# A change to a kernel

A Trainium2 kernel in Tile. Each change is traced through the code before it is run; then its result is given, and at the end why.

## The inputs

From the reference program:

~~~python
D_MODEL = 1024
BATCH = 1
SEQ = 256
DEPTH = 1
PLE_DIM = 256
EPS = 1e-6
SSD_HEADS = 16
SSD_HEAD_DIM = 64
SSD_INNER = SSD_HEADS * SSD_HEAD_DIM
SSD_GROUPS = 2
SSD_STATE = 64
SSD_CONV = 4
SSD_CHUNK = 128
SSD_CONV_CH = SSD_INNER + 2 * SSD_GROUPS * SSD_STATE
ATT_HEADS = 16
ATT_HEAD_DIM = 64
ATT_INNER = ATT_HEADS * ATT_HEAD_DIM
MOBA_BLOCK = 256
MOBA_TOPK = 3
MOBA_QCHUNK = 16
ROPE_THETA = 10000.0
IN_SPLITS = (SSD_INNER, SSD_CONV_CH, SSD_HEADS, ATT_INNER, ATT_INNER, ATT_INNER, D_MODEL, D_MODEL)
IN_WIDTH = 7440
N_GROUPS = 4
EXPERTS_PER_GROUP = 8
TOPK_IN_GROUP = 2
D_EXPERT = 256
kernel_name = "hybrid_ssd_moba_hiermoe_block"
~~~

The reference program's inputs, by name, type and shape:

~~~text
x: float32 [1, 256, 1024]
p: float32 [1, 1, 256, 256]
positions: int32 [1, 256]
attn_norm_w: float32 [1, 1024]
w_in: float32 [1, 1024, 7440]
conv_w: float32 [1, 4, 1280]
conv_b: float32 [1, 1280]
dt_bias: float32 [1, 16]
a_log: float32 [1, 16]
d_skip: float32 [1, 16]
ssd_norm_w: float32 [1, 1024]
w_ssd_out: float32 [1, 1024, 1024]
w_attn_out: float32 [1, 1024, 1024]
w_out: float32 [1, 1024, 1024]
moe_norm_w: float32 [1, 1024]
w_router_group: float32 [1, 1024, 4]
b_router_group: float32 [1, 4]
w_router_expert: float32 [1, 1024, 32]
b_router_expert: float32 [1, 32]
w_exp_gate: float32 [1, 4, 8, 1024, 256]
w_exp_up: float32 [1, 4, 8, 1024, 256]
w_exp_down: float32 [1, 4, 8, 256, 1024]
ple_norm_w: float32 [1, 1024]
w_ple: float32 [1, 256, 1024]
w_ple_gate: float32 [1, 1024, 1024]
final_norm_w: float32 [1024]
~~~

## The kernel

This version passes the check below. Parts that the changes do not touch are left out, as marked.

~~~python
from collections import deque
import numpy as np
import concourse.bass as bass
import concourse.tile as tile
from concourse import mybir
from concourse.bass import ds
F32 = mybir.dt.float32
F32R = mybir.dt.float32r
BF16 = mybir.dt.bfloat16
I32 = mybir.dt.int32
U32 = mybir.dt.uint32
AF = mybir.ActivationFunctionType
OP = mybir.AluOpType
AX = mybir.AxisListType
ET = mybir.EngineType
PSUM = bass.MemoryType.PSUM
DRAM = bass.MemoryType.DRAM
P = 128
D = 1024
S = 256
NT = S // P
NK = D // P
NE = 32
CAP = 32
NROUND = S // CAP
MAXOV = 16
EPS = 1e-6
NPAGE = 23
NQUART = 6
BIG = -1.0e30
MAGIC = 12582912.0
IN_CHUNKS = (
    [("bc", 2048, 256), ("x0", 1024, 512), ("x1", 1536, 512)]
    + [("t0", 2304, 464)]
    + [(f"t{i}", 2304 + 464 + 448 * (i - 1), 448) for i in range(1, 6)]
    + [("t6", 5008, 384)]
    + [("z0", 0, 512), ("z1", 512, 512)]
    + [("gs0", 5392, 512), ("gs1", 5904, 512), ("ga0", 6416, 512), ("ga1", 6928, 512)]
)
CST = {}
_o = 0
for _n, _w in (("ident", 128), ("tris", 128), ("ones", 128), ("slot1", 32), ("io32", 32), ("gid", 32), ("io16", 16),
               ("eid", 1), ("r32", 8)):
    CST[_n] = (_o, _w)
    _o += _w
CSTW = _o
CSA = {}
_o = 0
for _n, _w in (("triu", 128), ("zero", 128), ("cmask", 128), ("invf", 32)):
    CSA[_n] = (_o, _w)
    _o += _w
CSAW = _o
PAR = {}
_o = 0
for _n, _w in (("cw", 40), ("cb", 10), ("anw", 8), ("snw", 8), ("mnw", 8), ("pnw", 8), ("dskip", 8), ("alog", 16),
               ("dtb", 16), ("br", 36)):
    PAR[_n] = (_o, _w)
    _o += _w
PARW = _o
def two_over_pi_parts():
    from fractions import Fraction
    two_pi = Fraction("6.28318530717958647692528676655900576839433879875021164194988918461563281257241799725606965")
    r = 1 / two_pi
    parts = []
    e = -2
    for _ in range(6):
        q = Fraction(2) ** (e - 11)
        n = r // q
        parts.append(float(n * q))
        r -= n * q
        e -= 11
    return parts
def split_row_blocks(w, cols):
    out = []
    for c0, cw in cols:
        for h in range(2):
            out.append(w[h * 512:(h + 1) * 512, c0:c0 + cw].reshape(4, P, cw).transpose(1, 0, 2).reshape(-1))
    return np.concatenate(out)
def feature_cols(v):
    return v.reshape(-1, P).T
def lay_out(a):
# ... lines 82 to 85 left out
    def put(n, v):
        m, d = (CST, c) if n in CST else (CSA, ca)
        d[:, m[n][0]:m[n][0] + m[n][1]] = v
    put("ident", np.eye(P))
    put("triu", i[:, None] <= i[None, :])
    put("tris", i[:, None] < i[None, :])
# ... lines 92 to 98 left out
    put("eid", i[:, None])
    put("r32", CAP * np.arange(1, 9))
    f = lambda n: np.asarray(a[n])[0]
    par = np.concatenate([
        np.concatenate([feature_cols(f("conv_w")[t]) for t in range(4)], axis=1),
        feature_cols(f("conv_b")),
        feature_cols(f("attn_norm_w")),
        feature_cols(f("ssd_norm_w")),
        f("moe_norm_w").reshape(P, NK),
        feature_cols(f("ple_norm_w")),
        feature_cols(np.repeat(f("d_skip"), 64)),
        np.broadcast_to(f("a_log"), (P, 16)),
        np.broadcast_to(f("dt_bias"), (P, 16)),
        np.broadcast_to(np.concatenate([f("b_router_group"), f("b_router_expert")]), (P, 36)),
    ], axis=1)
    wr = np.concatenate([f("w_router_group"), f("w_router_expert")], axis=1)
    return {
        "cst": c,
        "csa": ca,
        "par": np.ascontiguousarray(par),
        "x": np.asarray(a["x"])[0],
        "p": np.asarray(a["p"])[0, 0],
        "pos": np.ascontiguousarray(np.asarray(a["positions"])[0].reshape(NT, P).T),
        "fnw": np.asarray(a["final_norm_w"])[None],
        "wr": wr.reshape(P, NK, 36),
        "w_in": split_row_blocks(f("w_in"), [(c0, cw) for _, c0, cw in IN_CHUNKS]),
        "w_so": split_row_blocks(f("w_ssd_out"), half),
        "w_ao": split_row_blocks(f("w_attn_out"), half),
        "w_o": split_row_blocks(f("w_out"), half),
        "w_pg": split_row_blocks(f("w_ple_gate"), half),
        "w_ple": f("w_ple"),
        "w_g": f("w_exp_gate").reshape(NE, D, 256),
        "w_u": f("w_exp_up").reshape(NE, D, 256),
        "w_d": f("w_exp_down").reshape(NE, 256, D),
    }
def build(tc, nc, A, out):
    from contextlib import ExitStack
    with ExitStack() as ctx:
        ctx.enter_context(tc.manual_schedule(engines={ET.SP}))
        emit(ctx, tc, nc, A, out)
def emit(ctx, tc, nc, A, out):
    V, SC, PE, G, SP = nc.vector, nc.scalar, nc.tensor, nc.gpsimd, nc.sync
    kp = ctx.enter_context(tc.tile_pool(name="keep", bufs=1))
    sm = ctx.enter_context(tc.tile_pool(name="small", bufs=2))
    pgp = ctx.enter_context(tc.tile_pool(name="pages", bufs=NPAGE))
    qp = ctx.enter_context(tc.tile_pool(name="quarter", bufs=NQUART))
    psp = ctx.enter_context(tc.tile_pool(name="psum", bufs=1, space=PSUM))
    drp = ctx.enter_context(tc.tile_pool(name="dram", bufs=1, space=DRAM))
    def pg(shape, name, dt=F32):
        return pgp.tile([P] + shape, dt, tag="pg", name=name)
    def qt(shape, name, dt=F32):
        return qp.tile([P] + shape, dt, tag="qt", name=name)
    def acc(shape, name):
        return psp.tile([P] + shape, F32, tag="acc", name=name, bufs=2)
    def ps1(shape, name, parts=P, dt=F32):
        return psp.tile([parts] + shape, dt, tag="s", name=name, bufs=2)
    def ps2(shape, name, parts=P, dt=F32):
        return psp.tile([parts] + shape, dt, tag="pt", name=name, bufs=1)
    def ps3(shape, name, parts=P):
        return psp.tile([parts] + shape, F32, tag="o", name=name, bufs=1)
    mm = lambda o, l, r, start, stop: PE.matmul(o, l, r, start=start, stop=stop, skip_group_check=True)
    cst = kp.tile([P, CSTW], F32, name="cst")
    par = kp.tile([P, PARW], F32, name="par")
    C = lambda n: cst[:, CST[n][0]:CST[n][0] + CST[n][1]]
    R = lambda n: par[:, PAR[n][0]:PAR[n][0] + PAR[n][1]]
    x_sb = pg([NT, D], "x_sb")
    early = pg([2048], "early")
    E_ = lambda n: early[:, CSA[n][0]:CSA[n][0] + CSA[n][1]]
    eo = [CSAW]
    def et(shape, parts=P):
        n = int(np.prod(shape))
        a = early[0:parts, eo[0]:eo[0] + n]
        eo[0] += n
        assert eo[0] <= 2048
        if len(shape) == 1:
            return a
        names = "abcd"[:len(shape)]
        return a.rearrange(f"p ({' '.join(names)}) -> p {' '.join(names)}", **dict(zip(names, shape)))
    SP.dma_start(x_sb[:, 0, :], A["x"][0:P, :])
    SP.dma_start(par, A["par"])
    SP.dma_start(x_sb[:, 1, :], A["x"][P:2 * P, :])
    SP.dma_start(cst, A["cst"])
    ident = C("ident")
    blocks = []
    off = 0
    for n, c0, cw in IN_CHUNKS:
        for h in range(2):
            blocks.append((n, h, "w_in", off, cw))
            off += P * 4 * cw
    for src in ("w_so", "w_ao"):
        for c in range(2):
            for h in range(2):
                blocks.append((f"{src}{c}", h, src, (c * 2 + h) * P * 2048, 512))
# ... lines 192 to 195 left out
    def w_load(b):
        n, h, src, off, cw = blocks[b]
        t = pg([4, cw], f"wr{b}")
        raws[b] = t
        ap = bass.AP(tensor=A[src].tensor, offset=A[src].offset + off, ap=[[4 * cw, P], [1, 4 * cw]])
        SP.dma_start(t.rearrange("p k c -> p (k c)"), ap)
    def split(hi, lo, src, pieces):
        n = src.shape[1]
        st = n // pieces
        for i in range(pieces):
            s = slice(i * st, (i + 1) * st)
            SC.copy(hi[:, s], src[:, s])
            V.tensor_tensor(lo[:, s], src[:, s], hi[:, s].bitcast(F32), op=OP.subtract)
    def w_split(b):
        cw = blocks[b][4]
        hi, lo = pg([4, cw], f"wh{b}", F32R), pg([4, cw], f"wl{b}", F32R)
        his[b], los[b] = hi, lo
        split(hi, lo, raws.pop(b), 4 if b < 2 else 2)
    w_load(0)
    w_load(1)
    pos_i = kp.tile([P, NT], I32, name="pos_i")
    SP.dma_start(pos_i, A["pos"])
    SP.dma_start(early[:, 0:CSAW], A["csa"])
    mhalf = kp.tile([P, 4], F32, name="mhalf")
    G.memset(mhalf, -0.5)
    def rms_inv(ss, n, scale, eps, name):
        v = sm.tile([P, n], F32, name="v" + name, tag="rv")
        r = sm.tile([P, n], F32, name="r" + name, tag="rr")
        V.tensor_scalar(v, ss, scale, eps, op0=OP.mult, op1=OP.add)
        G.tensor_tensor(r, v, mhalf[:, 0:n], op=OP.pow)
        return r
    hT_hi, hT_lo = pg([NK, S], "hT_hi", F32R), pg([NK, S], "hT_lo", F32R)
    xn = pg([NT, D], "xn")
    for t in range(NT):
        ss = sm.tile([P, 1], F32, name=f"ss{t}", tag="ss")
        if t == 0:
            SC.activation(xn[:, t, :], x_sb[:, t, :], AF.Square, accum_out=ss)
        else:
            V.scalar_tensor_tensor(xn[:, t, :], x_sb[:, t, :], 1.0, x_sb[:, t, :], op0=OP.mult, op1=OP.mult,
                                   accum_out=ss)
        inv = rms_inv(ss, 1, 1.0 / D, EPS, f"a{t}")
        V.tensor_scalar(xn[:, t, :], x_sb[:, t, :], inv, None, op0=OP.mult)
        for j in range(2):
            pt = ps1([4, P], f"hTp{t}{j}")
            for k4 in range(4):
                k = 4 * j + k4
                ts_ = slice(t * P, (t + 1) * P)
                PE.transpose(pt[:, k4, :], xn[:, t, k * P:(k + 1) * P], ident)
                SC.activation(hT_hi[:, k, ts_], pt[:, k4, :], AF.Copy, scale=R("anw")[:, k:k + 1])
                V.scalar_tensor_tensor(hT_lo[:, k, ts_], pt[:, k4, :], R("anw")[:, k:k + 1],
                                       hT_hi[:, k, ts_].bitcast(F32), op0=OP.mult, op1=OP.subtract)
    xn = None
    cwh = et([50])
    V.tensor_scalar(cwh, par[:, 0:50], 0.5, None, op0=OP.mult)
    CW = lambda tap, f: cwh[:, tap * 10 + f:tap * 10 + f + 1]
    CB = lambda f: cwh[:, 40 + f:41 + f]
    trig = {}
    def emit_trig():
        W2 = NT * 32
        posf = sm.tile([P, NT], F32, name="posf", tag="posf")
        V.tensor_copy(posf, pos_i)
        ang = sm.tile([P, W2], F32, name="ang", tag="ang")
        for t in range(NT):
            V.tensor_scalar(ang[:, t * 32:(t + 1) * 32], E_("invf"), posf[:, t:t + 1], None, op0=OP.mult)
        a1 = sm.tile([P, W2], F32R, name="ang1", tag="ang1")
        V.tensor_copy(a1, ang)
        a2 = sm.tile([P, W2], F32, name="ang2", tag="ang2")
        V.tensor_tensor(a2, ang, a1.bitcast(F32), op=OP.subtract)
        fr = et([W2])
        pr = sm.tile([P, W2], F32, name="pr", tag="pr")
        rd = sm.tile([P, W2], F32, name="rd", tag="rd")
        first = True
        parts = two_over_pi_parts()
        for part in parts:
            for src in (a1.bitcast(F32), a2):
                V.tensor_scalar(pr, src, part, None, op0=OP.mult)
                V.tensor_scalar(rd, pr, MAGIC, MAGIC, op0=OP.add, op1=OP.subtract)
                if first:
                    V.tensor_tensor(fr, pr, rd, op=OP.subtract)
                    first = False
                else:
                    V.tensor_tensor(pr, pr, rd, op=OP.subtract)
                    V.tensor_tensor(fr, fr, pr, op=OP.add)
        cs = et([NT, 64])
        sn = et([NT, 64])
        for dst, sh in ((cs, 0.25), (sn, 0.0)):
            q = sm.tile([P, W2], F32, name=f"q{sh}", tag="pr")
            r2 = sm.tile([P, W2], F32, name=f"rq{sh}", tag="rd")
            V.tensor_scalar(q, fr, sh, None, op0=OP.add)
            V.tensor_scalar(r2, q, MAGIC, MAGIC, op0=OP.add, op1=OP.subtract)
            V.tensor_tensor(q, q, r2, op=OP.subtract)
            V.tensor_scalar(q, q, 0.4999999, -0.4999999, op0=OP.min, op1=OP.max)
            SC.activation(dst[:, :, 32:64], q.rearrange("p (t f) -> p t f", t=NT), AF.Sin, scale=2.0 * np.pi)
        V.tensor_copy(cs[:, :, 0:32], cs[:, :, 32:64])
        V.tensor_scalar(sn[:, :, 0:32], sn[:, :, 32:64], -1.0, None, op0=OP.mult)
        trig["cs"], trig["sn"] = cs, sn
    emit_trig()
    T = {}
    def fm_chunk(b0, nf, rhs_hi, rhs_lo, name):
        ps = acc([nf, S], "ps_" + name)
        for h in range(2):
            ensure(b0 + h)
            hi, lo = his[b0 + h], los[b0 + h]
            for k4 in range(4):
                k = 4 * h + k4
                for f in range(nf):
                    fs = slice(f * P, (f + 1) * P)
                    st = k == 0 and f % 2 == 0
                    mm(ps[:, f, :], hi[:, k4, fs], rhs_hi[:, k, :], st, False)
                    mm(ps[:, f, :], hi[:, k4, fs], rhs_lo[:, k, :], False, False)
                    mm(ps[:, f, :], lo[:, k4, fs], rhs_hi[:, k, :], False, k == NK - 1)
                yield
            his.pop(b0 + h), los.pop(b0 + h)
        T[name] = ps
    def tm_chunk(b0, cw, name):
        ps = acc([NT, 512], "ps_" + name)
        for h in range(2):
            ensure(b0 + h)
            hi, lo = his[b0 + h], los[b0 + h]
            for k4 in range(4):
                k = 4 * h + k4
                for t in range(NT):
                    ts_ = slice(t * P, (t + 1) * P)
                    o = ps[:, t, 0:cw]
                    mm(o, hT_hi[:, k, ts_], hi[:, k4, :], k == 0, False)
                    mm(o, hT_hi[:, k, ts_], lo[:, k4, :], False, False)
                    mm(o, hT_lo[:, k, ts_], hi[:, k4, :], False, k == NK - 1)
                yield
            his.pop(b0 + h), los.pop(b0 + h)
        T[name] = ps
    loaded, splitted = [2], [0]
    def ensure(b):
        while splitted[0] <= min(b + 1, len(blocks) - 1):
            while loaded[0] <= min(splitted[0] + 1, len(blocks) - 1):
                w_load(loaded[0])
                loaded[0] += 1
            w_split(splitted[0])
            splitted[0] += 1
    def conv_silu(ps, raw, u, f0, nf, name):
        SC.copy(raw, ps)
        for f in range(nf):
            SC.activation(u[:, f, :], ps[:, f, :], AF.Identity, scale=CW(3, f0 + f), bias=CB(f0 + f))
        for f in range(nf):
            for d in (1, 2, 3):
                V.scalar_tensor_tensor(u[:, f, d:S], raw[:, f, 0:S - d], CW(3 - d, f0 + f), u[:, f, d:S],
                                       op0=OP.mult, op1=OP.add)
        SC.activation(raw, u, AF.Tanh)
        V.scalar_tensor_tensor(u, raw, 1.0, u, op0=OP.add, op1=OP.mult)
    def ev_bc():
        ssd_s = pg([4, 512], "ssd_s")
        T["ssd_s"] = ssd_s
        raw = ssd_s[:, 0].rearrange("p (f s) -> p f s", f=2)
        T["bc"] = ssd_s[:, 1].rearrange("p (f s) -> p f s", f=2)
        conv_silu(T.pop("ps_bc"), raw, T["bc"], 8, 2, "bc")
    def ev_x(c):
        if c == 0:
            T["xraw"] = pg([NK, S], "xraw")
            T["xs"] = pg([NK, S], "xsT")
        s = slice(4 * c, 4 * c + 4)
        conv_silu(T.pop(f"ps_x{c}"), T["xraw"][:, s], T["xs"][:, s], 4 * c, 4, f"x{c}")
        if c == 1:
            T.pop("xraw")
    def ev_t(i):
        ps = T.pop(f"ps_t{i}")
        cw = IN_CHUNKS[3 + i][2]
        a = 0
        if i == 0:
            V.tensor_tensor(T["dtv"], ps[:, :, 0:16], R("dtb")[:, None, :].to_broadcast([P, NT, 16]), op=OP.add)
            a = 16
        g = 448 * i
        while a < cw:
            w = g // D
            if w not in T:
                T[w] = pg([NT, D], f"qkv{w}")
            n = min(cw - a, D - g % D)
            SC.copy(T[w][:, :, g % D:g % D + n], ps[:, :, a:a + n])
            a += n
            g += n
    def ev_z(c):
        ps = T.pop(f"ps_z{c}")
        if c == 0:
            T["gz"] = pg([NK, S], "gz")
        g = T["gz"][:, 4 * c:4 * c + 4]
        SC.activation(g, ps, AF.Tanh, scale=0.5)
        V.scalar_tensor_tensor(g, g, 1.0, ps, op0=OP.add, op1=OP.mult)
    def ev_g(n, c):
        ps = T.pop(f"ps_{n}{c}")
        if c == 0:
            T["t" + n] = pg([NK, S], "t" + n)
        SC.activation(T["t" + n][:, 4 * c:4 * c + 4], ps, AF.Tanh, scale=0.5)
# ... lines 386 to 408 left out
    def ssd():
# ... lines 410 to 428 left out
        scr = drp.tile([16, NT, P], F32, name="scr")
        SC.dma_start(scr, acT)
        LT = []
# ... lines 432 to 445 left out
        pb = ps2([P], "btok")
        PE.transpose(pb, bc[:, 0, 0:P], ident)
        btok = et([P])
        SC.copy(btok, pb)
# ... lines 450 to 452 left out
        for c in range(NT):
            for j in range(2):
                px = ps1([4, P], f"xtok{c}{j}")
                for f in range(4):
                    PE.transpose(px[:, f, :], xs[:, 4 * j + f, c * P:(c + 1) * P], ident)
                V.tensor_tensor(Xdt[:, c, 512 * j:512 * j + 512].rearrange("p (h d) -> p h d", d=64),
                                px.rearrange("p f (a d) -> p (f a) d", d=64),
                                dt[:, c, 8 * j:8 * j + 8, None].to_broadcast([P, 8, 64]), op=OP.mult)
                yield
        XC = pg([NT, D], "XC")
# ... lines 463 to 506 left out
    def ssd_norm():
# ... lines 508 to 518 left out
        sc_ = sm.tile([P, 4], F32, name="ssqc", bufs=1)
# ... lines 520 to 524 left out
        for j in range(4):
            PE.transpose(pib[:, j, :], inv[:, j:j + 1].to_broadcast([P, P]), ident)
        hi, lo = pg([NK, S], "yn_hi", F32R), pg([NK, S], "yn_lo", F32R)
        for f in range(NK):
# ... lines 529 to 537 left out
    def rope(w):
        src = T.pop(w)
        dst = pg([NK, S], f"rT{w}")
        for t in range(NT):
            xv = src[:, t, :].rearrange("p (h d) -> p h d", d=64)
            tt = pg([2, 16, 64], f"ro{w}{t}")
            t1, t2 = tt[:, 0], tt[:, 1]
            cs = trig["cs"][:, t, None, :].to_broadcast([P, 16, 64])
            V.tensor_tensor(t1, xv, cs, op=OP.mult)
            for a in range(2):
                sn = trig["sn"][:, t, None, 32 * a:32 * a + 32].to_broadcast([P, 16, 32])
                V.tensor_tensor(t2[:, :, 32 * a:32 * a + 32], xv[:, :, 32 - 32 * a:64 - 32 * a], sn, op=OP.mult)
            V.tensor_tensor(t1, t1, t2, op=OP.add)
            yield
            t1f = t1.rearrange("p h d -> p (h d)")
            for j in range(2):
                pt = ps2([4, P], f"rt{w}{t}{j}")
                for f in range(4):
                    PE.transpose(pt[:, f, :], t1f[:, (4 * j + f) * P:(4 * j + f + 1) * P], ident)
                SC.copy(dst[:, 4 * j:4 * j + 4, t * P:(t + 1) * P], pt)
                yield
        T[f"r{w}"] = dst
    cm0 = E_("cmask")
    cm1 = early[:, CSA["zero"][0]:CSA["zero"][0] + 256]
    def attention():
        qT, kT, v = T.pop("r0"), T.pop("r1"), T.pop(2)
        OT_hi, OT_lo = pg([NK, S], "OT_hi", F32R), pg([NK, S], "OT_lo", F32R)
        H = 16
        pexp, ptT, po = {}, {}, {}
        def scores(h):
# ... lines 568 to 571 left out
            m = sm.tile([P, 2], F32, name=f"m{h}", tag="m", bufs=3)
# ... lines 573 to 575 left out
            nm = sm.tile([P, 2], F32, name=f"nm{h}", tag="nm", bufs=3)
            V.tensor_scalar(nm, m, -0.125, None, op0=OP.mult)
            e = qt([3 * P], f"e{h}")
            su = sm.tile([P, 2], F32, name=f"su{h}", tag="su", bufs=3)
# ... lines 580 to 585 left out
        def trans(h):
            e = pexp.pop(h)
            pt = ps2([3, P], f"eT{h}")
            for j in range(3):
                PE.transpose(pt[:, j, :], e[:, j * P:(j + 1) * P], ident)
            t = qt([3, P], f"eTs{h}")
            (SC.copy if h % 2 else V.tensor_copy)(t, pt)
            ptT[h] = t
        def pv(f):
            o = ps3([S], f"o{f}")
            for j in range(2):
                for hh in range(2):
                    h = 2 * f + hh
                    t = ptT[h].rearrange("p a b -> p (a b)")
                    r = (0, S) if j == 0 else (S, 3 * P)
                    mm(o[64 * hh:64 * hh + 64, j * P:S], v[:, j, 64 * h:64 * h + 64], t[:, r[0]:r[1]], j == 0, j == 1)
            for hh in range(2):
                ptT.pop(2 * f + hh)
            SC.copy(OT_hi[:, f, :], o)
            V.tensor_tensor(OT_lo[:, f, :], o, OT_hi[:, f, :].bitcast(F32), op=OP.subtract)
        for h in range(H + 3):
            if h < H:
                scores(h)
                yield
            if 0 <= h - 1 < H:
                trans(h - 1)
                yield
            if h >= 3 and h % 2:
                pv((h - 3) // 2)
                yield
        T["OT_hi"], T["OT_lo"] = OT_hi, OT_lo
    EW = {}
    nload = [0]
    def expert_load():
        i = nload[0]
        if i >= 3 * NE:
            return
        nload[0] += 1
        q, r = divmod(i, 12)
        e, w = 4 * q + r % 4, "gud"[r // 4]
        if w == "d":
            t = pg([2, D], f"wd{e}")
            SP.dma_start(t, A["w_d"][e].rearrange("(p c) d -> p c d", c=2))
        else:
            t = pg([NK, 256], f"w{w}{e}")
            SP.dma_start(t, A["w_" + w][e].rearrange("(p k) f -> p k f", k=NK))
        EW[w, e] = t
    sides = deque()
    def step(n=1):
        for _ in range(n):
            while sides:
                try:
                    next(sides[0])
                    break
                except StopIteration:
                    sides.popleft()
    step_no = [0]
    PRE = {}
    def run(gen, rate=1):
        for _ in gen:
            step(rate)
            step_no[0] += 1
            for _ in range(PRE.get(step_no[0], 0)):
                expert_load()
    b = 0
    T["dtv"] = kp.tile([P, NT, 16], F32, name="dtv")
    for n, c0, cw in IN_CHUNKS:
        if n[0] == "t":
            run(tm_chunk(b, cw, "ps_" + n))
        else:
            run(fm_chunk(b, cw // P, hT_hi, hT_lo, "ps_" + n))
        b += 2
        if n == "bc":
            ev_bc()
        elif n[0] == "x":
            ev_x(int(n[1]))
        elif n[0] == "t":
            ev_t(int(n[1:]))
            if n == "t0":
                sides.append(ssd())
            if n == "t2":
                sides.append(rope(0))
            if n == "t4":
                sides.append(rope(1))
            if n == "t6":
                sides.append(attention())
        elif n[0] == "z":
            ev_z(int(n[1]))
            if n == "z1":
                sides.appendleft(ssd_norm())
        else:
            ev_g(n[:2], int(n[2]))
    hT_hi = hT_lo = None
    for c in range(2):
        run(fm_chunk(b, 4, T["yn_hi"], T["yn_lo"], f"ps_so{c}"))
        b += 2
        s = slice(4 * c, 4 * c + 4)
        V.scalar_tensor_tensor(T["tgs"][:, s], T["tgs"][:, s], 1.0, T.pop(f"ps_so{c}"), op0=OP.add, op1=OP.mult)
    T.pop("yn_hi"), T.pop("yn_lo")
    while sides:
        step()
    mT_hi, mT_lo = pg([NK, S], "mT_hi", F32R), pg([NK, S], "mT_lo", F32R)
    for c in range(2):
        run(fm_chunk(b, 4, T["OT_hi"], T["OT_lo"], f"ps_ao{c}"))
        b += 2
        s = slice(4 * c, 4 * c + 4)
        ta, ts_ = T["tga"], T["tgs"]
        V.scalar_tensor_tensor(ta[:, s], ta[:, s], 1.0, T.pop(f"ps_ao{c}"), op0=OP.add, op1=OP.mult)
        V.tensor_tensor(ta[:, s], ta[:, s], ts_[:, s], op=OP.add)
        SC.copy(mT_hi[:, s], ta[:, s])
        V.tensor_tensor(mT_lo[:, s], ta[:, s], mT_hi[:, s].bitcast(F32), op=OP.subtract)
    for n in ("tga", "tgs", "OT_hi", "OT_lo"):
        T.pop(n)
    wrw = qt([NK, 64], "wrw")
    G.memset(wrw, 0.0)
    SP.dma_start(wrw[:, :, 0:36], A["wr"])
    V.tensor_tensor(wrw[:, :, 0:36], wrw[:, :, 0:36], R("mnw")[:, :, None].to_broadcast([P, NK, 36]), op=OP.mult)
    pso = [acc([D], f"pso{t}") for t in range(NT)]
    def out_proj():
        for h in range(2):
            for c in range(2):
                bb = b + 2 * h + c
                ensure(bb)
                hi, lo = his[bb], los[bb]
                for t in range(NT):
                    for k4 in range(4):
# ... lines 712 to 722 left out
    trisb = kp.tile([P, P], BF16, name="trisb")
    G.tensor_copy(trisb, C("tris"))
    onesb = kp.tile([P, P], BF16, name="onesb")
    G.memset(onesb, 1.0)
    lg = kp.tile([P, NT, 40], F32, name="lg")
    G.memset(lg[:, :, 4:8], BIG)
    mk = kp.tile([P, NT, NE], BF16, name="mk")
    comb = kp.tile([P, NT, NE], F32, name="comb")
    rk1 = kp.tile([P, NT, NE], F32, name="rk1")
    xmT = pg([NK, S], "xmT")
    h2_hi, h2_lo = pg([NT, D], "h2_hi", F32R), pg([NT, D], "h2_lo", F32R)
    def tn(shape, name, dt=F32):
        return sm.tile([P] + shape, dt, name=name, tag=name.rstrip("01"), bufs=2)
    later = []
    for t in range(NT):
# ... lines 738 to 744 left out
        for j in range(2):
            pt = ps1([4, P], f"xmT{t}{j}")
            for k4 in range(4):
                PE.transpose(pt[:, k4, :], x_sb[:, t, 4 * j + k4::NK], ident)
            (SC.copy if j else V.tensor_copy)(xmT[:, 4 * j:4 * j + 4, ts_], pt)
        for k in range(NK):
            mm(plg, xmT[:, k, ts_], wrw[:, k, :], k == 0, k == NK - 1)
# ... lines 752 to 792 left out
        later.append(combine)
    xmT = pso = None
    def gather(dst, rhs_of, n, name):
        for j in range(2):
            pgt = acc([4, n], f"gat{name}{j}")
            for k4 in range(4):
                k = 4 * j + k4
                for t in range(NT):
                    for i, src in enumerate((h2_hi, h2_lo)):
                        st = t == 0 and i == 0 and (k4 * n) % 512 == 0
                        mm(pgt[:, k4, :], src[:, t, k::NK], rhs_of(t), st, t == NT - 1 and i == 1)
            for k4 in range(4):
                k = 4 * j + k4
                if k % 2:
                    SC.activation(dst[:, k, :], pgt[:, k4, :], AF.Copy, scale=R("mnw")[:, k:k + 1])
                else:
                    V.tensor_scalar(dst[:, k, :], pgt[:, k4, :], R("mnw")[:, k:k + 1], None, op0=OP.mult)
    def hidden(pgu, n, name):
        hq = qt([512], "hq" + name)
        hd = hq[:, 0:256]
        SC.activation(hd[0:n], pgu[:, 0:256], AF.Tanh, scale=0.5)
        V.scalar_tensor_tensor(hd[0:n], hd[0:n], 1.0, pgu[:, 0:256], op0=OP.add, op1=OP.mult)
        V.scalar_tensor_tensor(hd[0:n], hd[0:n], 0.5, pgu[:, 256:512], op0=OP.mult, op1=OP.mult)
        pt = ps2([2, n], "hdT" + name)
        for c in range(2):
            PE.transpose(pt[:, c, :], hd[0:n, c::2], ident[0:n, 0:n])
        hT = hq[:, 256:512].rearrange("p (c n) -> p c n", c=2)
        SC.copy(hT[:, :, 0:n], pt)
        return hT
    def weights_T(sq, n, name):
        pw = ps2([NT, P], "swT" + name, parts=n)
        for t in range(NT):
            PE.transpose(pw[:, t, :], sq[:, t * n:(t + 1) * n], ident)
        sw = sq[:, 256:512].rearrange("p (t n) -> p t n", t=NT)
        SC.copy(sw[0:n], pw)
        return sw
    def scatter(sw, y, n, name):
        for t in range(NT):
            po = acc([D], f"sca{name}{t}")
            for c in range(2):
                s = slice(512 * c, 512 * c + 512)
                mm(po[:, s], sw[0:n, t, :], y[c][0:n], True, True)
                V.tensor_tensor(x_sb[:, t, s], x_sb[:, t, s], po[:, s], op=OP.add)
    hTg = {}
    def quad(q):
        if q % 2 == 0:
            g = pg([NK, 256], f"hTg{q}")
            sel = qt([NT, 8, CAP], f"sel{q}", F32R)
            for t in range(NT):
                V.tensor_tensor(sel[:, t], rk1[:, t, 4 * q:4 * q + 8, None].to_broadcast([P, 8, CAP]),
                                C("slot1")[:, None, :].to_broadcast([P, 8, CAP]), op=OP.is_equal)
            gather(g, lambda t: sel[:, t].rearrange("p e c -> p (e c)"), 256, str(q))
            hTg[q], hTg[q + 1] = (g, sel), (g, sel)
            while later:
                later.pop(0)()
        g, sel = hTg.pop(q)
        sel = sel[:, :, 4 * (q % 2):4 * (q % 2) + 4, :]
        o0 = P * (q % 2)
        es = range(4 * q, 4 * q + 4)
        pgu = ps1([512], f"gu{q}")
        for i, w in enumerate("gu"):
            for k in range(NK):
                for j, e in enumerate(es):
                    mm(pgu[32 * j:32 * j + 32, 256 * i:256 * i + 256], g[:, k, o0 + 32 * j:o0 + 32 * j + 32],
                       EW[w, e][:, k, :], k == 0, k == NK - 1)
            for e in es:
                EW.pop((w, e))
            prefetch(4)
        sq = qt([512], f"selw{q}")
        for t in range(NT):
            V.tensor_tensor(sq[:, t * P:(t + 1) * P].rearrange("p (e c) -> p e c", e=4), sel[:, t].bitcast(F32),
                            comb[:, t, 4 * q:4 * q + 4, None].to_broadcast([P, 4, CAP]), op=OP.mult)
        sw = weights_T(sq, P, str(q))
        hT = hidden(pgu, P, str(q))
        py = acc([D], f"py{q}")
        for c in range(2):
            for n in range(2):
                s = slice(512 * n, 512 * n + 512)
                for j, e in enumerate(es):
                    mm(py[32 * j:32 * j + 32, s], hT[:, c, 32 * j:32 * j + 32], EW["d", e][:, c, s], c == 0, c == 1)
        for e in es:
            EW.pop(("d", e))
        prefetch(4)
        y = [qt([512], f"ye{q}{c}") for c in range(2)]
        for c in range(2):
            SC.copy(y[c], py[:, 512 * c:512 * c + 512])
        scatter(sw, y, P, str(q))
    PG_ORDER = [(0, 0), (0, 1), (1, 0), (1, 1)]
    pgraw, tail = [], {}
    def tail_load(i):
        if i == 0:
            tail["pin"] = qt([NT, 256], "pin")
            SP.dma_start(tail["pin"], A["p"].rearrange("(t p) f -> p t f", p=P))
            tail["wple"] = pg([2, D], "wple")
            SP.dma_start(tail["wple"], A["w_ple"].rearrange("(k p) d -> p k d", p=P))
        elif i <= 4:
            kh, c = PG_ORDER[i - 1]
            raw = pg([4, 512], f"pgr{i}")
            SP.dma_start(raw.rearrange("p k c -> p (k c)"),
                         bass.AP(tensor=A["w_pg"].tensor, offset=A["w_pg"].offset + (2 * c + kh) * P * 2048,
                                 ap=[[2048, P], [1, 2048]]))
            pgraw.append(raw)
        elif i == 5:
            tail["fnw"] = pg([D], "fnwb")
            SP.dma_start(tail["fnw"], bass.AP(tensor=A["fnw"].tensor, offset=A["fnw"].offset, ap=[[0, P], [1, D]]))
    tails = [0]
    def prefetch(n):
        for _ in range(n):
            if nload[0] < 3 * NE:
                expert_load()
            elif tails[0] < 6:
                tail_load(tails[0])
                tails[0] += 1
    def overflow():
        pc = ps2([1], "ocnt", parts=NE)
        for t in range(NT):
            mm(pc, mk[:, t, :], onesb[:, 0:1], t == 0, t == NT - 1)
        ind = tn([8], "oind")[0:NE]
        cnt = tn([1], "ocn")[0:NE]
        V.tensor_copy(cnt, pc)
        V.tensor_scalar(ind, C("r32")[0:NE], cnt, None, op0=OP.is_lt)
        ext = tn([1], "oext")[0:NE]
        V.tensor_reduce(ext, ind, axis=AX.X, op=OP.add)
        pb = ps2([1], "obase", parts=NE)
        mm(pb, C("tris")[0:NE, 0:NE], ext, True, True)
        base = tn([1], "obs")[0:NE]
        V.tensor_copy(base, pb)
        posr = tn([8], "opos")[0:NE]
        V.tensor_scalar(posr, C("io16")[0:NE, 0:8], base, None, op0=OP.add)
        oh = tn([8, MAXOV], "ooh")[0:NE]
        V.tensor_tensor(oh, C("io16")[0:NE, None, :].to_broadcast([NE, 8, MAXOV]),
                        posr[:, :, None].to_broadcast([NE, 8, MAXOV]), op=OP.is_equal)
        V.tensor_tensor(oh, oh, ind[:, :, None].to_broadcast([NE, 8, MAXOV]), op=OP.mult)
        rhs = tn([2 * MAXOV + 1], "orhs")[0:NE]
        V.tensor_reduce(rhs[:, 0:MAXOV], oh.rearrange("p r i -> p i r"), axis=AX.X, op=OP.add)
        V.tensor_scalar(rhs[:, 0:MAXOV], rhs[:, 0:MAXOV], C("eid")[0:NE], None, op0=OP.mult)
        V.tensor_tensor(oh, oh, C("r32")[0:NE, :, None].to_broadcast([NE, 8, MAXOV]), op=OP.mult)
        V.tensor_reduce(rhs[:, MAXOV:2 * MAXOV], oh.rearrange("p r i -> p i r"), axis=AX.X, op=OP.add)
        V.tensor_copy(rhs[:, 2 * MAXOV:], ext)
        pl = ps2([2 * MAXOV + 1], "olist")
        mm(pl, C("ones")[0:NE, :], rhs, True, True)
        lst = kp.tile([P, 2 * MAXOV + 1], F32, name="olst")
        V.tensor_copy(lst, pl)
        lsi = kp.tile([1, 2 * MAXOV + 1], I32, name="olsi")
        V.tensor_copy(lsi, pl[0:1, :])
        nov = nc.values_load(lsi[0:1, 2 * MAXOV:2 * MAXOV + 1], min_val=0, max_val=MAXOV - 1,
                             skip_runtime_bounds_check_because="512 choices fill at most 15 rounds beyond the first")
        with tc.For_i(0, nov, 1) as it:
            e = nc.values_load(lsi[0:1, ds(it, 1)], engines=[ET.SP, ET.DVE], min_val=0, max_val=NE - 1,
                               skip_runtime_bounds_check_because="an index of an expert")
            wg, wu, wd = pg([NK, 256], "owg"), pg([NK, 256], "owu"), pg([2, D], "owd")
            SP.dma_start(wg, A["w_g"][ds(e, 1)].rearrange("a (p k) f -> p (a k) f", k=NK))
            SP.dma_start(wu, A["w_u"][ds(e, 1)].rearrange("a (p k) f -> p (a k) f", k=NK))
            SP.dma_start(wd, A["w_d"][ds(e, 1)].rearrange("a (p c) d -> p (a c) d", c=2))
            cur = sm.tile([P, NT, 2], F32, name="ocur", bufs=1)
            off = sm.tile([P, 1], F32, name="ooff", bufs=1)
            V.tensor_copy(off, lst[:, ds(it + MAXOV, 1)])
            V.tensor_copy(cur[:, :, 0:1], rk1[:, :, ds(e, 1)])
            V.tensor_copy(cur[:, :, 1:2], comb[:, :, ds(e, 1)])
            so = sm.tile([P, NT, CAP], F32R, name="oso", bufs=1)
            sow = qt([512], "osow")
            slots = sm.tile([P, CAP], F32, name="oslt", bufs=1)
            V.tensor_scalar(slots, C("slot1"), off, None, op0=OP.add)
            for t in range(NT):
                V.tensor_scalar(so[:, t], slots, cur[:, t, 0:1], None, op0=OP.is_equal)
                V.tensor_scalar(sow[:, t * CAP:(t + 1) * CAP], so[:, t].bitcast(F32), cur[:, t, 1:2], None, op0=OP.mult)
            g = qt([NK, CAP], "ohTg")
            gather(g, lambda t: so[:, t], CAP, "o")
            pgu = ps1([512], "guo", parts=CAP)
            for i, w in enumerate((wg, wu)):
                for k in range(NK):
                    mm(pgu[:, 256 * i:256 * i + 256], g[:, k, :], w[:, k, :], k == 0, k == NK - 1)
            sw = weights_T(sow, CAP, "o")
            hT = hidden(pgu, CAP, "o")
            y = [qt([512], f"yo{c}") for c in range(2)]
            for n in range(2):
                s = slice(512 * n, 512 * n + 512)
                py = ps1([512], f"pyo{n}", parts=CAP)
                for c in range(2):
                    mm(py, hT[:, c, 0:CAP], wd[:, c, s], c == 0, c == 1)
                SC.copy(y[n][0:CAP], py)
            scatter(sw, y, CAP, "o")
    prefetch(12)
    quad(0)
    quad(1)
    overflow()
    for q in range(2, 8):
        quad(q)
    prefetch(6)
    pin, wple, fnw = tail["pin"], tail.pop("wple"), tail["fnw"]
    ppt = ps2([2, S], "ppT")
    for k in range(2):
        for t in range(NT):
            PE.transpose(ppt[:, k, t * P:(t + 1) * P], pin[:, t, k * P:(k + 1) * P], ident)
    pT = qt([2, S], "pT")
    SC.copy(pT, ppt)
    pe_ = pg([NT, D], "pemb")
    for t in range(NT):
        for c in range(2):
            s = slice(512 * c, 512 * c + 512)
            pp = ps1([512], f"pp{t}{c}")
            for k in range(2):
                mm(pp, pT[:, k, t * P:(t + 1) * P], wple[:, k, s], k == 0, k == 1)
            SC.activation(pe_[:, t, s], pp, AF.Copy, scale=0.5)
    wple = None
    gw = []
    for i in range(4):
        hi, lo = pg([4, 512], f"pgh{i}", F32R), pg([4, 512], f"pgl{i}", F32R)
        split(hi, lo, pgraw[i], 4)
        pgraw[i] = None
        gw.append((hi, lo))
    x3_hi, x3_lo = pg([NK, S], "x3_hi", F32R), pg([NK, S], "x3_lo", F32R)
    inv3 = []
    junk = pg([NT, D], "junk3")
    for t in range(NT):
        ts_ = slice(t * P, (t + 1) * P)
        for j in range(2):
            pt = ps1([4, P], f"x3T{t}{j}")
            for k4 in range(4):
                k = 4 * j + k4
                PE.transpose(pt[:, k4, :], x_sb[:, t, k * P:(k + 1) * P], ident)
                SC.activation(x3_hi[:, k, ts_], pt[:, k4, :], AF.Copy, scale=R("pnw")[:, k:k + 1])
                V.scalar_tensor_tensor(x3_lo[:, k, ts_], pt[:, k4, :], R("pnw")[:, k:k + 1],
                                       x3_hi[:, k, ts_].bitcast(F32), op0=OP.mult, op1=OP.subtract)
        ss = tn([1], f"ss3{t}")
        SC.activation(junk[:, t, :], x_sb[:, t, :], AF.Square, accum_out=ss)
        inv = rms_inv(ss, 1, 1.0 / D, EPS, f"p{t}")
        hinv = tn([1], f"hinv{t}")
        V.tensor_scalar(hinv, inv, 0.5, None, op0=OP.mult)
        inv3.append(hinv)
    for t in range(NT):
        pgate = acc([D], f"pgate{t}")
        ts_ = slice(t * P, (t + 1) * P)
        for kh, c in PG_ORDER if t == 0 else sorted(PG_ORDER, key=lambda b: b[1]):
            hi, lo = gw[PG_ORDER.index((kh, c))]
            o = pgate[:, 512 * c:512 * c + 512]
            for k4 in range(4):
                k = 4 * kh + k4
                mm(o, x3_hi[:, k, ts_], hi[:, k4, :], k == 0, False)
                mm(o, x3_hi[:, k, ts_], lo[:, k4, :], False, False)
                mm(o, x3_lo[:, k, ts_], hi[:, k4, :], False, k == NK - 1)
        ss = tn([2], f"ssf{t}")
        fin = pg([2, D], f"fin{t}")
        for c in range(2):
            s = slice(512 * c, 512 * c + 512)
            th = fin[:, 0, s]
            SC.activation(th, pgate[:, s], AF.Tanh, scale=inv3[t])
            V.scalar_tensor_tensor(th, th, 1.0, pe_[:, t, s], op0=OP.add, op1=OP.mult)
            V.tensor_tensor(x_sb[:, t, s], x_sb[:, t, s], th, op=OP.add)
            SC.activation(th, x_sb[:, t, s], AF.Square, accum_out=ss[:, c:c + 1])
        st = tn([1], f"sst{t}")
        V.tensor_tensor(st, ss[:, 0:1], ss[:, 1:2], op=OP.add)
        inv = rms_inv(st, 1, 1.0 / D, EPS, f"f{t}")
        for c in range(2):
            s = slice(512 * c, 512 * c + 512)
            V.scalar_tensor_tensor(fin[:, 1, s], x_sb[:, t, s], inv, fnw[:, s], op0=OP.mult, op1=OP.mult)
            SP.dma_start(out[t * P:(t + 1) * P, s], fin[:, 1, s])
def kernel(**inputs):
    import concourse.bacc as bacc
    from concourse.bass_utils import run_bass_kernel_spmd
    nc = bacc.Bacc("TRN2", target_bir_lowering=False, num_devices=1)
    arrays = lay_out(inputs)
    aps = {n: nc.dram_tensor("in_" + n, v.shape, mybir.dt.from_np(v.dtype), kind="ExternalInput").ap()
           for n, v in arrays.items()}
    out = nc.dram_tensor("out", (S, D), F32, kind="ExternalOutput").ap()
    with tile.TileContext(nc) as tc:
        build(tc, nc, aps, out)
    r = run_bass_kernel_spmd(nc, [{"in_" + n: np.ascontiguousarray(v) for n, v in arrays.items()}], core_ids=[0])
    return r.results[0]["out"].reshape(1, S, D)
~~~

## The check

Each version is built for the chip and then run in the instruction-level simulator with its race detector on. The run must end, and the outputs must be finite and agree with the reference within bounds. A version can fail by a data race, a semaphore race, a deadlock, NaN or inf, wrong values, a read of memory that it has not written, or a refusal by the build. The simulator fills memory that was never written with NaN and refuses most reads of bytes that still belong to an earlier tile. Tile gives a tile its slot at its first write; tiles of one tag take their slots in the order in which the code first writes them, while other ready work may be reordered; a deadlock over slots is found when the kernel is built. The race detector takes semaphore waits and drains, with what follows from them, as order. Queue order serves between TensorE's matmuls and transposes, except in the row-tile case below; on another engine it does not order a compute instruction's write after an earlier compute instruction's read, whatever the distance. It also counts as data races, when nothing orders them, two engines on one PSUM bank and 32-partition quadrant, reads included; two matmuls from different row tiles of one tiling mode into one bank and quadrant; and two Pool instructions in which different Q7 cores both read or both write the same 16 partitions, the cores being counted from each operand's start partition. A wait on an engine's compute instruction covers its earlier compute instructions. Most reads of SBUF or PSUM bytes last written under another tensor's name are refused, padding included.

## Change 1, to the kernel above

~~~diff
--- before.py
+++ after.py
@@ -22,10 +22,12 @@
 NK = D // P
 NE = 32
 CAP = 32
+PREFETCH = {}
+NRING = 18
 NROUND = S // CAP
 MAXOV = 16
 EPS = 1e-6
-NPAGE = 23
+NPAGE = 22
 NQUART = 6
 BIG = -1.0e30
 MAGIC = 12582912.0
@@ -142,6 +144,7 @@
     sm = ctx.enter_context(tc.tile_pool(name="small", bufs=2))
     pgp = ctx.enter_context(tc.tile_pool(name="pages", bufs=NPAGE))
     qp = ctx.enter_context(tc.tile_pool(name="quarter", bufs=NQUART))
+    gp = ctx.enter_context(tc.tile_pool(name="gathered", bufs=1))
     psp = ctx.enter_context(tc.tile_pool(name="psum", bufs=1, space=PSUM))
     drp = ctx.enter_context(tc.tile_pool(name="dram", bufs=1, space=DRAM))
     def pg(shape, name, dt=F32):
@@ -239,8 +242,10 @@
             pt = ps1([4, P], f"hTp{t}{j}")
             for k4 in range(4):
                 k = 4 * j + k4
+                PE.transpose(pt[:, k4, :], xn[:, t, k * P:(k + 1) * P], ident)
+            for k4 in range(4):
+                k = 4 * j + k4
                 ts_ = slice(t * P, (t + 1) * P)
-                PE.transpose(pt[:, k4, :], xn[:, t, k * P:(k + 1) * P], ident)
                 SC.activation(hT_hi[:, k, ts_], pt[:, k4, :], AF.Copy, scale=R("anw")[:, k:k + 1])
                 V.scalar_tensor_tensor(hT_lo[:, k, ts_], pt[:, k4, :], R("anw")[:, k:k + 1],
                                        hT_hi[:, k, ts_].bitcast(F32), op0=OP.mult, op1=OP.subtract)
@@ -289,7 +294,6 @@
         V.tensor_copy(cs[:, :, 0:32], cs[:, :, 32:64])
         V.tensor_scalar(sn[:, :, 0:32], sn[:, :, 32:64], -1.0, None, op0=OP.mult)
         trig["cs"], trig["sn"] = cs, sn
-    emit_trig()
     T = {}
     def fm_chunk(b0, nf, rhs_hi, rhs_lo, name):
         ps = acc([nf, S], "ps_" + name)
@@ -640,7 +644,7 @@
                 except StopIteration:
                     sides.popleft()
     step_no = [0]
-    PRE = {}
+    PRE = PREFETCH
     def run(gen, rate=1):
         for _ in gen:
             step(rate)
@@ -662,6 +666,7 @@
         elif n[0] == "t":
             ev_t(int(n[1:]))
             if n == "t0":
+                emit_trig()
                 sides.append(ssd())
             if n == "t2":
                 sides.append(rope(0))
@@ -836,7 +841,7 @@
     hTg = {}
     def quad(q):
         if q % 2 == 0:
-            g = pg([NK, 256], f"hTg{q}")
+            g = gp.tile([P, NK, 256], F32, tag="hTg", name=f"hTg{q}")
             sel = qt([NT, 8, CAP], f"sel{q}", F32R)
             for t in range(NT):
                 V.tensor_tensor(sel[:, t], rk1[:, t, 4 * q:4 * q + 8, None].to_broadcast([P, 8, CAP]),
@@ -972,7 +977,7 @@
                     mm(py, hT[:, c, 0:CAP], wd[:, c, s], c == 0, c == 1)
                 SC.copy(y[n][0:CAP], py)
             scatter(sw, y, CAP, "o")
-    prefetch(12)
+    prefetch(NRING - nload[0])
     quad(0)
     quad(1)
     overflow()
@@ -1011,6 +1016,8 @@
             for k4 in range(4):
                 k = 4 * j + k4
                 PE.transpose(pt[:, k4, :], x_sb[:, t, k * P:(k + 1) * P], ident)
+            for k4 in range(4):
+                k = 4 * j + k4
                 SC.activation(x3_hi[:, k, ts_], pt[:, k4, :], AF.Copy, scale=R("pnw")[:, k:k + 1])
                 V.scalar_tensor_tensor(x3_lo[:, k, ts_], pt[:, k4, :], R("pnw")[:, k:k + 1],
                                        x3_hi[:, k, ts_].bitcast(F32), op0=OP.mult, op1=OP.subtract)
~~~

### Trace

1. Hunks, in order.
- Constants: `PREFETCH = {}`, `NRING = 18`, `NPAGE` 23 to 22 (tag `pg`, 8 KiB slots).
- New pool `gathered`, bufs=1.
- Norm section: four transposes into `pt` (tag `s`), then four pairs of evacuations.
- `emit_trig()` leaves its place before `T = {}`; touches `early`, `ang`, `pr`, `rd`.
- `PRE = PREFETCH`.
- `emit_trig()` now runs after `ev_t(0)`, before `sides.append(ssd())`.
- `g` in `quad` moves from tag `pg` to `gp`, tag `hTg`.
- `prefetch(12)` becomes `prefetch(NRING - nload[0])`.
- Tail: transposes of `x3T` grouped as in the norm section.

2. Space. A page holds `[NT, D]` fp32: 2*1024*4 = 8192 bytes. `hTg` is `[NK, 256]` fp32: 8*256*4 = 8192 bytes. One page is removed and one slot of the same size is added, so the net change is 0 bytes.

3. Grouped transposes. Does an evacuation meet a transpose into its bank? `pt` is `[4, P]` fp32, 2 KiB, one bank. For t=0, j=0, the PE writes columns 0..511 in four instructions, then `SC.activation` and `V.scalar_tensor_tensor` read the slices. The Trainium skill's PSUM page forbids two engines on one bank and quadrant at once, and the Tile layer serializes same-bank pairs within a tensor. A transpose clears only written-bits, not data, so slice 0 survives slices 1 to 3. The second loop recomputes `k` in both places; `ts_` is set in the second loop of the first section and above in the tail. The last trip (t=1, j=1, k=7) writes `hT_hi[:, 7, 128:256]`. Indices match the old ones.

4. Moved `emit_trig`. Does the `early` bump allocator give other offsets? `et` is called for `cwh` (50), then `fr` (64), `cs` (128), `sn` (128). Between the old and new place `conv_silu`, `ev_bc`, `ev_x`, `ev_t(0)` call no `et`. `ssd()` is a generator: its body starts at the first `next`, after the move. So the order and the total against `eo[0] <= 2048` stay the same, as far as the printed lines show. `invf` in `early` is loaded by `SP.dma_start(early[:, 0:CSAW], A["csa"])`, long before. The readers `trig["cs"]` and `trig["sn"]` are in `rope`, appended at t2, two chunks later. All words are written before the first read.

5. `PREFETCH` is empty, so `PRE.get(step_no[0], 0)` returns 0 always and `nload[0]` is 0 at the prefetch: 18 - 0 = 18 loads.

6. Which weights are those 18? With `divmod(i, 12)`: i = 0..11 are gate, up, down of experts 0..3; 12..15 gate of 4..7; 16, 17 up of 4, 5. Quad 0 needs 0..11. Each quad pops 4 gate, loads 4, pops 4 up, loads 4, pops 4 down, loads 4. The live count stays 18. Quad 1 needs up to i = 23; quad 0 has brought `nload` to 30. No `EW` lookup misses.

7. Do 22 pages hold the expert section? Live there: `x_sb`, `h2_hi`, `h2_lo` = 3, plus 18 weights = 21. `hTg` no longer counts. `early` was last read by the attention section and `xmT` by the router. A release depends on a tile's accessors, so 22 - 21 = 1 page is free. Each replacement load comes in program order after the matmuls that free four pages, so no load waits for a later consumer.

8. The overflow loop wants `owg`, `owu`, `owd`, three pages, while 18 loaded weights belong to quads 2 and 3, which run after it: 21 + 3 = 24 against 22. Is that a cycle? First writes on SP go `wg`, `wu`, `wd`. `wg` takes the free page. Its eight matmuls need only `g`, which comes from `gather` through `acc` and `ohTg`, none of which needs `wu`. In `for i, w in enumerate((wg, wu))` all reads of `wg` come before any of `wu`, so the page returns after those eight; `wu` takes it, is read by eight, returns it; `wd` takes it last and is read only in the `pyo` matmuls. The loop can run serially on one page. This holds if a release follows the last accessor. If it instead followed the lifetime of the Python names `wg`, `wu`, `wd` (the code's `xn = None` and `T.pop` hint at care about names), the build would find a deadlock, and `early`, still held through `cm0`, would fill the last page too. This remains a risk.

9. Projection phase with 22 pages. `x_sb`, `early`, `hT_hi`, `hT_lo` make 4. `ensure(b)` holds two hi/lo pairs and up to two raws: 6. Side tiles in `ga` can be `tgs`, `tga`, `r0`, `r1`, `v`, `OT_hi`, `OT_lo`, `yn_hi`, `yn_lo`: 9, making 19, plus whatever `ssd` and `ssd_norm` hold. Their lines are left out, so the total cannot be formed. A full pool merely stalls unless the freeing reader itself waits for the stalled write or for work behind it.

10. Single `hTg` slot. `g` of q=2 is first written by the evacuations in `gather`, after quad 1's last `g` read. Those reads need `pgu` and `EW` of quad 1 only. Does an `acc` order close a ring? `gat2` comes after `py1` and `sca1`, which do not depend on `hTg2`. The wait is one-way, and the write-after-read is ordered by the slot release.

11. Earlier tail loads. Tail loads begin after 96 - 18 = 78 prefetches: quads 0..5 use 72, quad 6's first call 76, its second call takes experts 94, 95, then tails 0 and 1. So `pin` takes a `qt` slot in quad 6. Held there: `sel6`, `pin`, `selw6`, `hq6`, `ye60`, `ye61` = 6 = `NQUART`. `selw7` needs `hq6`'s slot, free after the `py6` matmuls; `hq7` needs one from `selw6` or a `ye6`, free after scatter 6, which needs nothing of quad 7. It fits.
Pages: `wple`, four `pgr`, `fnw` replace popped weights, so 21 is not exceeded. The late `prefetch(6)` finds `tails[0]` at 6 and does nothing.

12. Tail pages: `x_sb`, `fnw`, `pe_`, eight of `gw`, two `x3`, `junk`, two `fin` = 16, below 22. Values are unchanged everywhere: loads are merely earlier and the arithmetic is the same.

13. Weighing. No race, wrong value or uninitialized read follows from any hunk. The riskiest new access is the overflow loop's page allocation with one free slot, closed by the loop order that finishes `wg` before `wu` and `wu` before `wd`. The residual fault would be a slot deadlock found at build, there or in the unprinted `ssd` lines with one page fewer. The forecast is a pass, with a slot deadlock as the main alternative.

Verdict before the run: it passes the check (chance of passing: 60 in 100).

### Result

The version deadlocked.

~~~text
DeadlockException: Deadlock detected!
Tile owg_3605 (needed by I-3589, BassTileLoopBlock from kernel.py::945) is waiting for a slot of tag 'pg' of pool 'pages' (bufs=22); only 21 of that tag's slots are held (by h2_hi_3059, h2_lo_3060, wd10_3490, wd11_3492, wd8_3454, wd9_3456, wg10_3395, wg11_3397, wg12_3494, wg13_3496, wg14_3530, wg15_3532, wg8_3359, wg9_3361, wu10_3450, wu11_3452, wu12_3534, wu13_3536, wu8_3399, wu9_3401, x_sb_79), but this control-flow block can't start until as many are free as its body uses.
If the tiles on a line above must be live at the same time, raise bufs= for their tag or give some of them another tag.
  line 1065, in kernel: with tile.TileContext(nc) as tc:
~~~

## Trying a fix

The message says that `tc.For_i` cannot start: 21 of the 22 `pg` slots are held and the block wants free at its start as many as its body uses. The body loads `owg`, `owu` and `owd`, three pages if none is shared; one is free, so serial reuse inside the body does not help. The held tiles are `x_sb`, `h2_hi`, `h2_lo` and loads 24 to 41, 18 weights of quads 2 and 3. Only those quads free them, and they come after `overflow()`. `NRING = 18` set this off, with `NPAGE = 22`. A repair that keeps the body's three `pg` tiles has to leave three pages free at the loop. Postponing quad 1's last four loads past it leaves five free and restores the ring of 18; lowering `NRING` to 16 would shrink the ring everywhere.

~~~diff
--- before.py
+++ after.py
@@ -878,5 +878,6 @@
         for e in es:
             EW.pop(("d", e))
-        prefetch(4)
+        if q != 1:
+            prefetch(4)
         y = [qt([512], f"ye{q}{c}") for c in range(2)]
         for c in range(2):
@@ -982,4 +983,5 @@
     quad(1)
     overflow()
+    prefetch(4)
     for q in range(2, 8):
         quad(q)
~~~

At the loop `nload[0]` is 38, so loads 24 to 37 hold 14 pages, and with the three kept tiles 17; five are free for a body of three. The four postponed loads follow the loop and bring the count to 42, so every later `EW` lookup and tail load is as before. The held list shows no projection tile, so that phase fitted. What remains is the tail in quad 6, where `pin` makes six quarter tiles, and any race the deadlock hid. A pass is likely. Chance of passing: 82 in 100.

The patched version passed the check.

The run confirms that the block starts and that no further slot shortage or race hid behind it; the patched version was not run on a chip. With five pages free, it does not show whether the block claims exactly three. The patch cures the shortage for the check and keeps the 18-load ring elsewhere. It gives up having `wg14`, `wg15`, `wu12` and `wu13` requested ahead of the loop.

## Why change 1 failed

The deciding rule comes from the message: a control-flow block "can't start until as many are free as its body uses". Tiles whose readers can run only after the block cannot make room for it, whatever reuse the body would allow.

The unchanged loop was safe before: of 23 pages, `prefetch(12)` left 12 weights and the three kept tiles held, 15 in all, so 8 were free at its start.

On a chip. The build stops while the instructions are being ordered, so no program exists and nothing reaches a chip.

The trace in hindsight. Step 8 went wrong. It had the right place and the right sum, "21 + 3 = 24 against 22", then closed it with "The loop can run serially on one page". That assumed slots pass from `owg` to `owu` to `owd` inside the body, as in straight-line code. The entry condition of `with tc.For_i(0, nov, 1) as it:` was never questioned. Three `pg` calls inside that block against one free page, with `for q in range(2, 8):` after it, showed the shortage to anyone who knows that a block needs its slots free at entry.

The doubt raised there was also aimed wrongly: it blamed Python name lifetimes and feared that `early` still held a page. The message lists no `early`.

Step 13 repeats the false closure. Step 11 says "experts 94, 95"; these are load indices, the down weights of experts 30 and 31. The shortage feared in the unprinted `ssd` lines is not what the message reports, and the patched version built without a deadlock there.

To carry over. When a change prefetches deeper or shrinks a pool ahead of a Tile loop block, count the slots held at its entry by tiles that the block itself uses or whose readers can run only after it, and require the free remainder to cover every tile of that tag the body first writes (where the tag has a slot for each tile the body uses), without counting on reuse between different tiles inside it.
